# A change to a kernel

A Trainium2 kernel in raw Bass. Each change is traced through the code before it is run; then its result is given, and at the end why.

## The inputs

From the reference program:

~~~python
D_MODEL = 1024
BATCH = 1
SEQ = 1024
DEPTH = 2
DEC_BATCH = 8
DEC_SEQ = 1
PAST_LEN = 1024
PAGE_SIZE = 128
HEAD_DIM = 64
N_HEADS_EVEN = D_MODEL // HEAD_DIM
HEADS_A = N_HEADS_EVEN // 2
HEADS_B = N_HEADS_EVEN - HEADS_A
D_A = HEADS_A * HEAD_DIM
D_B = HEADS_B * HEAD_DIM
D_MIX_EVEN = D_A + D_B
P_EVEN = 3 * D_A + HEADS_A + 3 * D_B
SCALE = HEAD_DIM ** -0.5
ROPE_DIM = HEAD_DIM // 4
ROPE_THETA = 500000.0
Q_BLOCK = 128
DILATIONS = (1, 4, 16)
DIL_BAND = 128
WIN_MAX = DIL_BAND * max(DILATIONS)
CHUNK = 128
D_C = D_MODEL
C_GROUPS = 8
C_GROUP_DIM = D_C // C_GROUPS
D_FF = -(-8 * D_MODEL // (3 * 256)) * 256
N_EVEN = (DEPTH + 1) // 2
N_ODD = DEPTH // 2
NORM_EPS = 1e-6
kernel_name = 'fox_dilated_gmlp_hybrid_step'
~~~

The reference program's inputs, by name, type and shape:

~~~text
x_prompt: float32 [1, 1024, 1024]
x_sample: float32 [8, 1, 1024]
cache_a_k: float32 [1, 80, 128, 8, 64]
cache_a_v: float32 [1, 80, 128, 8, 64]
cache_a_logf: float32 [1, 80, 128, 8]
state_b_k: float32 [1, 8, 1024, 8, 64]
state_b_v: float32 [1, 8, 1024, 8, 64]
page_table: int32 [8, 8]
norm_mix: float32 [2, 1024]
norm_ffn: float32 [2, 1024]
w_in_even: float32 [1, 1024, 3080]
b_forget: float32 [1, 8]
g_q_a: float32 [1, 64]
g_k_a: float32 [1, 64]
g_q_b: float32 [1, 64]
g_k_b: float32 [1, 64]
w_out_even: float32 [1, 1024, 1024]
w_in_c: float32 [1, 1024, 2048]
g_v_c: float32 [1, 1024]
b_v_c: float32 [1, 1024]
w_spatial: float32 [1, 8, 128, 128]
b_spatial: float32 [1, 8, 128]
w_out_c: float32 [1, 1024, 1024]
w_gate_up: float32 [2, 1024, 5632]
w_down: float32 [2, 2816, 1024]
~~~

## The kernel

This version passes the check below. Parts that the changes do not touch are left out, as marked.

~~~python
from contextlib import ExitStack
import concourse.bass as bass
from concourse import mybir
ALU = mybir.AluOpType
ACT = mybir.ActivationFunctionType
AX = mybir.AxisListType.X
F32 = mybir.dt.float32
F32R = mybir.dt.float32r
BF16 = mybir.dt.bfloat16
I32 = mybir.dt.int32
P = 128
D = 1024
KT = D // P
SEQ = 1024
NS = 8
T = NS + SEQ
# ... lines 17 to 22 left out
GF = 2
STEPS = FT // GF
HN = 258
HT = 2 * HN
HALVES = (HT, 0)
# ... lines 28 to 32 left out
BLOCKS = [(0, NS + 3 * P), (NS + 3 * P, 3 * P), (NS + 6 * P, 2 * P)]
NB = len(BLOCKS)
RAW = 2
SPL = 6
# ... lines 37 to 56 left out
        self.sem, self.start = sem, start
    def wait(self, eng, value):
        if not isinstance(value, int) or value > 0:
            eng.wait_ge(self.sem, value + self.start)
# ... lines 61 to 66 left out
def build(nc, a):
    with ExitStack() as ctx:
# ... lines 69 to 96 left out
        xT = place("xT", [P, KT, T])
        xh_memory = used[0]
        Xh = place("Xh", [P, KT, T], F32R)
        Xl = place("Xl", [P, KT, T], F32R)
# ... lines 101 to 104 left out
        stage_memory = used[0]
        def at(name, memory, shape, dt=F32):
            return nc.alloc_sbuf_tensor_at(name, shape, dt, offset=memory)
        BW = BLOCKS[0][1]
        unit_memory = (overlay + 31) // 32 * 32 + 4 * 1024 * RAW
        high_memory, low_memory = unit_memory, unit_memory + 4 * 1024 * SPL
        TILE = 4 * HT
        side_memory = stage_memory + 12 * TILE
        TA = at("TA", stage_memory, [P, 12, HT], F32R)
        TBh = at("TBh", high_memory + 4096, [P, 3, HT], F32R)
        TBl = at("TBl", low_memory + 4096, [P, 3, HT], F32R)
        xTr = at("xTr", xt_memory, [P, KT, T], F32R)
        TBf = at("TBf", lfp_memory, [P, HT], F32R)
        TBe = at("TBe", side_memory + 23808, [P, HT], F32R)
        acc_all = at("acc_all", side_memory, [P, T])
        acc_sq = [acc_all[:, c0:c0 + n] for c0, n in BLOCKS]
        quarters = [[at(f"quarters{h}{j}", m, [P, 2 * HT]) for j, m in enumerate(
# ... lines 122 to 127 stand in the diff
        held_all = at("held", side_memory + 17632, [P, 4, HN])
        held = [held_all[:, j, :] for j in range(4)]
        s4 = at("s4", side_memory + 21760, [P, 512])
        rawu = [at(f"rawu{j}", side_memory + 4096 * j, [P, 1024]) for j in range(2)]
        rawg = raw
        PLACES = (6, 7, 8, 9, 10, 0, 1)
        Rh = [at(f"Rh{q}", high_memory + 2048 * x, [P, 512], F32R)[:, :] for q, x in enumerate(PLACES)]
        Rl = [at(f"Rl{q}", low_memory + 2048 * x, [P, 512], F32R)[:, :] for q, x in enumerate(PLACES)]
        s1 = at("s1", high_memory + 2048 * 11, [P, 512])
        s2 = at("s2", low_memory + 2048 * 11, [P, 512])
        first_s1 = at("first_s1", side_memory + 19712, [P, 512])
        first_s2 = at("first_s2", side_memory + 23808, [P, 512])
        rawh_all = at("rawh", (overlay + 31) // 32 * 32, [P, 2, HT])
        rawh = [rawh_all[:, j, :] for j in range(2)]
        early_raw = [s1, s2, at("early_raw2", (overlay + 31) // 32 * 32 + 2 * TILE, [P, 512])]
        late_raw = [at("late_raw0", side_memory + 25152, [P, 512]), at("late_raw1", lfp_memory, [P, 512]), at("late_raw2", high_memory, [P, 512])]
        late_ring = [[at(f"late_ring{q}{x}", side_memory + 4128 + 4096 * q + 2048 * x, [P, 512], F32R)[:, :] for x in range(2)] for q in range(3)]
        norm_end = stage_memory + 17248
        used[0] = norm_end
        def t_tile(low, h, q):
            if h == 0:
                return TA[:, 6 * low + q, :]
            if q < 3:
                return (TBl if low else TBh)[:, q, :]
            if q < 5:
                return xTr[:, 2 * low + q + 1, HALVES[0]:HALVES[0] + HT]
            return (TBe if low else TBf)[:, :]
# ... lines 155 to 174 left out
        fT = place("fT", [HEADS, T])
        cneg = place("cneg", [HEADS, SEQ])
        lf_t = [place(f"lf_t{j}", [P, TT, HEADS]) for j in range(4)]
        used[0] = stage_memory
# ... lines 179 to 181 left out
        VM_EARLY = at("VM_EARLY", stage_memory, [P, 6, D])
        VM_LATE = at("VM_LATE", side_memory + 4128, [P, 2, D])
        vs = at("vs", side_memory + 12320, [NS, D])
        ug = [at("ug0", side_memory + 25152, [P, BLOCKS[0][1]])]
        used[0] = lfp_memory
        Xv = nc.alloc_sbuf_tensor_at("Xv", [P, KT, STACK], F32R, offset=lfp_memory)
        assert KT * STACK <= BLOCKS[0][1]
        ug.append(place("ug1", [P, BLOCKS[0][1]]))
# ... lines 190 to 192 left out
        bvrep = at("bvrep", side_memory + 4128, [P, D])
        bsrow = at("bsrow", side_memory + 8224, [1, D])
        used[0] = side_memory + 16416
# ... lines 196 to 200 left out
        assert used[0] <= side_memory + 16960
        wT = at("wT", side_memory + 16960, [P, KT, P])
        RT = at("RT", side_memory + 21056, [P, KT, P])
        wsp = at("wsp", side_memory + 21056, [P, D])
        yt = [at(f"yt{j}", m, [P, D]) for j, m in enumerate(
            [low_memory] + [x + 4096 * y for y in (5, 4) for x in (low_memory, high_memory)]
# ... lines 207 to 214 left out
        KR = 6
# ... lines 216 to 278 left out
        h_dram = nc.dram_tensor("h_dram", (2, FT, P, HT), F32).ap()
# ... lines 280 to 301 left out
        def load_unit(sp, n, slot, src, shape):
            positive_wait(sp, split_done, n - RAW + 1)
            dst = raw[slot % RAW][:, :]
            if shape:
                dst = dst.rearrange("p (a b) -> p a b", a=shape)
            with nc.allow_non_contiguous_dma("512-byte and longer runs"):
                return sp.dma_start(dst, src).then_inc(raw_in[slot % RAW], 16)
# ... lines 309 to 324 left out
        def split_unit(pool, n, slot, released):
# ... lines 326 to 330 left out
            pool.tensor_tensor(l[:, :], r[:, :], h[:, :].bitcast(F32), ALU.subtract).then_inc(split_done, 1)
# ... lines 332 to 340 left out
        def remainder_unit(pool, n):
            pool.wait_ge(split_high, n + 1)
            pool.tensor_tensor(Wl[n % SPL][:, :], early_home(n)[:, :], Wh[n % SPL][:, :].bitcast(F32),
                               ALU.subtract).then_inc(split_done, 1)
# ... lines 345 to 356 left out
        def norm_square(act, s, t, b, m):
            c0, n = BLOCKS[b]
            s["summed"].wait(act, t - 1)
            square = (sq_late if s is NORMS[2] else sq)[t % 2]
            act.activation(square[:, 0:n], xT[:, m, c0:c0 + n], ACT.Square).then_inc(s["squared"].sem, 1)
        def late_bank(t):
            return 6 + t % 2
        def late_square(act, s, t, b, m):
            c0, n = BLOCKS[b]
            s["root"].wait(act, NB - 1)
            s["summed"].wait(act, t - 1)
            act.activation(ps[:, late_bank(t), 0:n], xT[:, m, c0:c0 + n], ACT.Square).then_inc(s["squared"].sem, 1)
        def last_square(act, s, t, b, m):
            c0, n = BLOCKS[b]
            s["summed"].wait(act, NB * KT - 6)
            act.activation(sq[t % 2][:, 0:n], xT[:, m, c0:c0 + n], ACT.Square).then_inc(s["squared"].sem, 1)
# ... lines 373 to 415 left out
        def gain_high(act, s, g, h, m):
            c = half_columns(h)
            act.activation(Xh[:, m, c], xT[:, m, c], ACT.Copy, scale=gains[:, g, m:m + 1]).then_inc(s["high"].sem, 1)
        def gain_low(dve, s, g, h, m):
            c = half_columns(h)
            s["high"].wait(dve, KT * h + m + 1)
            dve.scalar_tensor_tensor(Xl[:, m, c], xT[:, m, c], gains[:, g, m:m + 1], Xh[:, m, c].bitcast(F32),
                                     ALU.mult, ALU.subtract).then_inc(s["low_dve"].sem, 1)
# ... lines 424 to 490 left out
        def forget_products(pe, b):
            c0, w = BLOCKS[b]
# ... lines 493 to 495 left out
            chain(ps[:, 7, 0:w], unit_products(BASE_FG, c0, w)).then_inc(f_ps, 1)
# ... lines 497 to 506 left out
        def input_low(eng, tt):
            r, t0 = token_rows(tt), token_columns(tt)
            eng.wait_ge(x_high, tt + 1)
            eng.tensor_tensor(Xl[:, :, t0:t0 + r], hx[tt % 2][:, :, 0:r], Xh[:, :, t0:t0 + r].bitcast(F32),
                              ALU.subtract).then_inc(x_low_dve if tt < X_DVE else x_low_pool, 1)
# ... lines 512 to 529 left out
        def input_high(act, tt):
            r, t0 = token_rows(tt), token_columns(tt)
            act.wait_ge(x_scaled, tt + 1)
            act.activation(Xh[:, :, t0:t0 + r], hx[tt % 2][:, :, 0:r], ACT.Copy).then_inc(x_high, 1)
# ... lines 534 to 543 left out
        def input_scale(dve, tt):
# ... lines 545 to 549 left out
            dve.tensor_tensor(hx[tt % 2][:, :, 0:r], ps[:, bank:bank + 2, :].rearrange("p b (m t) -> p (b m) t", m=4)[:, :, 0:r],
                              gains[:, 0, :].unsqueeze(2).to_broadcast([P, KT, r]), ALU.mult).then_inc(x_scaled, 1)
# ... lines 552 to 604 left out
        def in_store(act, i, c, tt, q):
            r = token_rows(tt)
            dst = qkv_sample[c][i] if tt == 0 else qkv_prompt[c][i, (tt - 1) * P:tt * P, :]
            act.wait_ge(z_done, i * NZT + q + 1)
            act.dma_start(dst, zt[q % NZ][0:r, :]).then_inc(z_out[q % NZ], 16)
# ... lines 610 to 680 left out
        def in_dve(dve):
# ... lines 682 to 746 left out
            dve.tensor_tensor(Xs[:, :, LOW_ROW:STACK], hx[0][:, :, 0:NS], Xh[:, :, 0:NS].bitcast(F32), ALU.subtract).then_inc(stack_in, 1)
            dve.wait_ge(split_high, 2)
            dve.tensor_tensor(Wl[1][:, :], raw_first[1][:, :], Wh[1][:, :].bitcast(F32), ALU.subtract).then_inc(first_low, 1)
            input_scale(dve, 1)
            dve.wait_ge(split_high, 4)
            dve.tensor_tensor(Wl[3][:, :], raw_first[3][:, :], Wh[3][:, :].bitcast(F32), ALU.subtract).then_inc(first_low, 1)
# ... lines 753 to 764 left out
        def forget_copy(dve, b):
            c0, w = BLOCKS[b]
            dve.wait_ge(f_ps, b + 1)
            dve.tensor_copy(fT[:, c0:c0 + w], ps[0:HEADS, 7, 0:w]).then_inc(f_out, 1)
        def forget_scores(dve):
# ... lines 770 to 773 left out
            dve.tensor_tensor(lf_t[2][:, :, :], z, rstd[:, :].unsqueeze(2).to_broadcast([P, TT, HEADS]), ALU.mult).then_inc(x_rstd, 1)
            dve.wait_ge(x_rstd, TT + 1)
            dve.tensor_tensor(lf_t[0][:, :, :], lf_t[2][:, :, :], bf[:, :].unsqueeze(1).to_broadcast([P, TT, HEADS]), ALU.add).then_inc(lg, 1)
            dve.wait_ge(lg, 1)
            dve.scalar_tensor_tensor(lf_t[1][:, :, :], lf_t[0][:, :, :], -1.0, lf_t[0][:, :, :], ALU.mult, ALU.max).then_inc(lg, 1)
        def forget_logs(dve):
            dve.wait_ge(lg_a, 2)
            dve.scalar_tensor_tensor(lft[:, :, :], lf_t[0][:, :, :], 0.0, lf_t[3][:, :, :], ALU.min, ALU.subtract).then_inc(lg, 1)
# ... lines 782 to 785 left out
        def forget_operands(dve):
            dve.tensor_tensor(ustr[:, :], ones[:, :], tri[:, :], ALU.subtract)
            dve.tensor_tensor(lnd[:, :, :], lft[0:NS, 0, :].unsqueeze(1).to_broadcast([NS, NS, HEADS]),
                              ident[0:NS, 0:NS].unsqueeze(2).to_broadcast([NS, NS, HEADS]), ALU.mult).then_inc(lg, 1)
# ... lines 790 to 882 left out
        PAIRS = 8
        STEPS_OF_PAIR = 5
        NUNIT = STEPS_OF_PAIR * PAIRS
        QK_AT = {0: 0, 1: 1, 2: 2, 3: 3}
        PARTS = [(512, 1024), (256, 512), (0, 256)]
# ... lines 888 to 900 left out
        def slots(u):
            lo = sum(len(unit(v)[1]) for v in range(u - u % STEPS_OF_PAIR, u))
            return lo, lo + len(unit(u)[1])
        def pieces(u, c):
            tiles = unit(u)[1]
# ... lines 906 to 961 left out
        def load_first_bias(eng, part):
            lo, hi = PARTS[part]
            eng.dma_start(bias[:, :, lo:hi], c_dram[0:2, lo:hi].partition_broadcast(P)).then_inc(bias_in[part], 16)
# ... lines 965 to 972 left out
        def load_pair_values(eng, it, part):
            lo, hi = ((0, 4), (4, 8))[part]
            grp, cols = it // 4, slice(it % 4 * P, (it % 4 + 1) * P)
            positive_wait(eng, pv_ps, STEPS_OF_PAIR * (it - 1) + (0, 4)[part])
            eng.dma_start(pair_values(it, lo, hi),
                          a["v_prompt"][grp, lo * P:hi * P, cols].rearrange("(t p) e -> p t e", p=P)).then_inc(v_in[part], 16)
        def att_sp(sp):
            def load_key(it, j):
                n = LOG * it + j
                positive_wait(sp, log_done, n - KR + 1)
                dst = kring[j % KR]
# ... lines 984 to 988 left out
                if j == LOG - 1:
                    sp.dma_start(dst[P // 2:P // 2 + NS, :], a["k_sample"][1]).then_inc(kring_in[j % KR], 16)
            def load_values(it, tiles):
                for j in tiles:
                    positive_wait(sp, values_ps, it)
                    cached_rows(sp, it, j, a["cache_a_v"], a["state_b_v"], ring[:, ring_slot(j), :]).then_inc(ring_in[VALUE_ORDER.index(j) // 2], 16)
# ... lines 995 to 1023 left out
        def att_pool(pool):
# ... lines 1025 to 1039 left out
            def split_out(u):
                it, tiles = unit(u)
                n = len(tiles)
                of_tiles = slice(tiles[0], tiles[-1] + 1, max(1, tiles[-1] - tiles[0]))
                high = Xh[:, it, NS:].rearrange("p (t q) -> p t q", q=P)[:, of_tiles, :]
# ... lines 1045 to 1047 left out
                pool.tensor_tensor(high, out, zeros[:, :].unsqueeze(2).to_broadcast([P, n, P]), ALU.add).then_inc(o_high, 1)
                pool.wait_ge(o_high, u + 1)
                pool.tensor_tensor(low, out, high.bitcast(F32), ALU.subtract).then_inc(o_low, 1)
# ... lines 1051 to 1078 left out
        def att_pe(pe):
            def scores(u, c):
                it, tiles = unit(u)
# ... lines 1082 to 1135 left out
            def window(u):
# ... lines 1137 to 1141 left out
                it, tiles = unit(u)
# ... lines 1143 to 1211 left out
        def att_act(act):
            def numerators(u, h):
                if u >= NUNIT:
                    return
                lo = slots(u)[0]
# ... lines 1217 to 1267 left out
        def att_dve(dve):
            def step(ins):
                ins.then_inc(dch, 1)
            def biased(u, c):
                if u >= NUNIT:
                    return
                it, tiles = unit(u)
# ... lines 1275 to 1281 left out
                lo = slots(u)[0]
                for i, qt, c0, c1, at_ in pieces(u, c):
                    n, s0 = P * (qt + 1), first_block(u, i) * P
                    for h in range(2):
                        row = bias_home(it)[:, h, c0:c1] if it < PAIRS // 2 else dist[:, SEQ - n + c0:SEQ - n + c1]
# ... lines 1287 to 1290 left out
                        dve.tensor_tensor_reduce(S2[h][u % 2][:, s0 + c0:s0 + c1], ps[:, 2 * (x % 2) + h, at_:at_ + c1 - c0], row, -SCALE, start,
                                                 ALU.add, ALU.min, accum_out=least[:, lo + i, h:h + 1]).then_inc(s_biased, 1)
            def reciprocals(u):
                if not 0 <= u < NUNIT:
                    return
                lo, hi = slots(u)
                dve.wait_ge(p_done, 2 * u + 2)
                dve.reciprocal(rl[:, lo:hi, :], lsum[:, lo:hi, :]).then_inc(rl_done, 1)
# ... lines 1299 to 1335 left out
            def sample_mask(it, u):
# ... lines 1337 to 1339 left out
                dve.scalar_tensor_tensor(MV[:, :].rearrange("p (h e) -> p h e", h=HEADS),
                                         ps[:, 7, :].rearrange("p (h e) -> p h e", h=HEADS), wl_[:, 0:1],
                                         hmask[:, 0:HEADS].unsqueeze(2).to_broadcast([P, HEADS, HD]), ALU.mult, ALU.mult).then_inc(dmask, 1)
# ... lines 1343 to 1346 left out
            def samples_out():
                dve.wait_ge(osamp, NS)
                dve.tensor_copy(Xh[:, :, 0:NS], oS[:, :, :]).then_inc(osamp, 1)
                dve.wait_ge(osamp, NS + 1)
                dve.tensor_tensor(Xl[:, :, 0:NS], oS[:, :, :], Xh[:, :, 0:NS].bitcast(F32), ALU.subtract).then_inc(osamp, 1)
# ... lines 1352 to 1363 left out
            for u in range(-2, NUNIT):
# ... lines 1365 to 1375 left out
                tiles = log_tiles(u)
                biased(u + 2, 1)
                for sample, tile in tiles:
                    log_sum(sample, tile)
                if tiles and tiles[-1][1] == LOG - 1:
                    sample_logits(tiles[-1][0])
# ... lines 1382 to 1401 left out
        def narrow_unit(pe, base, order, j, ps_done, ps_free, input_done, bank_free, within=None):
            b, m = order[j]
            n = base + m
            c0, w = BLOCKS[b]
# ... lines 1406 to 1412 left out
            chain(ps[:, j % 6, 0:w], unit_products(n, c0, w), within).then_inc(ps_done.sem, 1)
# ... lines 1414 to 1416 left out
        def narrow_pe(pe, base, order, ps_done, ps_free, norm, input_done, bank_free, first=0):
            for j, (b, m) in enumerate(order):
# ... lines 1419 to 1430 left out
                pe.wait_ge(*ATT_DONE)
        def out_narrow(pe, j):
            narrow_unit(pe, BASE_OUT, ORDER_OUT, j, op_ps, op_free, lambda b: outputs_ready(pe, b),
                        lambda j: pe.wait_ge(s_biased, ALL_BIASED))
        TAIL = NB * KT - 6
        def residual_dve(dve, order, ps_done, ps_free, norm, f, g):
            def add(j):
                b, m = order[j]
                c0, w = BLOCKS[b]
                ps_done.wait(dve, j + 1)
                x = xT[:, m, c0:c0 + w]
# ... lines 1442 to 1449 stand in the diff
                (low_dve if c in LOW_DVE else low_pool)(dve, f, "G", 0, c)
            first = last_of_block(order, LAST_BLOCKS[0]) + 2
            for j in range(first):
                add(j)
# ... lines 1454 to 1464 stand in the diff
            norm["rstd"].wait(dve, 2)
# ... lines 1466 to 1511 stand in the diff
                ps_free.wait(act, j + 1)
                norm_square(act, norm, j, b, m)
            def late(j):
                b, m = order[j]
                ps_free.wait(act, j + 1)
                if j < NB * KT - 2:
                    late_square(act, norm, j, b, m)
                else:
                    last_square(act, norm, j, b, m)
            first = last_of_block(order, LAST_BLOCKS[0]) + 2
# ... lines 1522 to 1524 left out
            rest = list(range(first, TAIL))
            for j in range(4):
                early_high(act, f, j)
                if len(rest) > 1:
                    square(rest.pop(0))
            for j in rest:
# ... lines 1531 to 1536 left out
            high(act, f, "G", 0, 0)
# ... lines 1538 to 1540 left out
            high(act, f, "G", 0, 1)
# ... lines 1542 to 1545 left out
            high(act, f, "G", 0, 2)
# ... lines 1547 to 1549 left out
            high(act, f, "G", 0, 3)
            operand_high(act, f, 0, 2, 2)
            operand_high(act, f, 0, 2, 3)
            high(act, f, "G", 0, 4)
# ... lines 1554 to 1558 left out
            high(act, f, "G", 0, 5)
            late(TAIL + 5)
            high(act, f, "G", 0, 6)
        def residual_pool(pool, base, order, norm, f):
            def add(j):
                b, m = order[j]
                norm_add(pool, norm, j, b, m == 0)
# ... lines 1566 to 1571 left out
            else:
                for j in range(begun):
                    add(j)
                split_ahead(pool, base + 6)
                for j in range(begun, begun + 2):
                    add(j)
                split_ahead(pool, base + 7)
                for j in range(begun + 2, TAIL):
                    add(j)
        SUM_ORDER = (1, 2, 5, 4)
        LOW_DVE = (1, 2, 4)
# ... lines 1583 to 1589 stand in the diff
        BANK_OF = (0, 1, 3, 2)
        TILE_OF = ((0, 0), (0, 1), (1, 1), (1, 0))
        DOWNS = 4 * FT
        LAST_UNIT = 3 * FT
        WEIGHTS_AHEAD = 3
        LAST_BANKS = (1, 3, 5, 7, 0, 2, 4, 6)
        def layer_of(f):
            return FFN.index(f)
        def is_last(i):
            return isinstance(i, int) and i == STEPS - 1
        def raws_of(kind, i):
# ... lines 1601 to 1610 left out
        def high(act, f, kind, i, c):
            if c in SUM_ORDER:
                f["sums"].wait(act, i * 8 + 4 * KINDS[kind] + SUM_ORDER.index(c) + 1)
# ... lines 1614 to 1622 left out
        def low_pool(pool, f, kind, i, c):
            f["w_high"].wait(pool, in_place(kind, i, c))
            pool.tensor_tensor(Rl[c][:, :], source(kind, i, c), Rh[c][:, :].bitcast(F32), ALU.subtract).then_inc(f["low_pool"].sem, 1)
        def low_dve(dve, f, kind, i, c):
            f["w_high"].wait(dve, in_place(kind, i, c))
            dve.tensor_tensor(Rl[c][:, :], source(kind, i, c), Rh[c][:, :].bitcast(F32), ALU.subtract).then_inc(f["low_dve"].sem, 1)
        def sums(dve, f, kind, i):
# ... lines 1630 to 1638 left out
            dve.tensor_tensor(x2[:, :], x1[:, :], a0[:, 0:512], ALU.subtract).then_inc(f["sums"].sem, 1)
            dve.tensor_tensor(a1[:, 0:512], a0[:, 0:512], a1[:, 0:512], ALU.subtract).then_inc(f["sums"].sem, 1)
            f["sums"].wait(dve, done + 2)
            dve.tensor_tensor(s4[:, :], a0[:, 512:1024], x2[:, :], ALU.subtract).then_inc(f["sums"].sem, 1)
        def scaled(dve, f, g, h, m, out, lo, hi):
            c = slice(HALVES[h] + lo, HALVES[h] + hi)
            dve.scalar_tensor_tensor(out, xT[:, m, c], gains[:, g, m:m + 1], acc_all[:, c], ALU.mult, ALU.mult).then_inc(f["x_sum"].sem, 1)
        def quarter(h, j, first, count=1):
            return quarters[h][j][:, first * HN:(first + count) * HN]
        def ready_columns(h):
            return EARLY if h == 0 else HT
        def operand_early(dve, f, g, j):
            q = quarters[0][j]
            scaled(dve, f, g, 0, j, q[:, EARLY:HT], EARLY, HT)
            scaled(dve, f, g, 0, 4 + j, q[:, HT + EARLY:2 * HT], EARLY, HT)
        def early_columns(low, j):
            return (Xl if low else Xh)[:, 4 + j, BLOCKS[2][0]:T]
# ... lines 1656 to 1682 stand in the diff
                return X[:, j, c0 + phase * HN:c0 + (phase + 1) * HN]
            if phase == 2:
                return t_tile(low, h, 4 + j // 2)[:, j % 2 * HN:(j % 2 + 1) * HN]
            return t_tile(low, h, j) if phase == 4 else X[:, 4 + j, c0:c0 + ready_columns(h)]
        def operand_source(h, j, phase):
            if phase < 3:
                return quarter(h, j, 0)
            return quarter(h, j, 0, 2) if phase == 4 else quarters[h][j][:, HT:HT + ready_columns(h)]
        def tile_row(h, phase, k):
            return ENDS[h][k] if phase == 4 else k
        def operand_high(act, f, h, phase, k):
            j = tile_row(h, phase, k)
# ... lines 1695 to 1711 stand in the diff
                t = operand(low, h, j, 2) if c == 2 else t_tile(low, h, j)
                return t if c == 2 else t[:, HN:HT] if c == 5 else t[:, 0:HN]
            row, col = {0: (j, 0), 1: (j, HN), 3: (4 + j, 0), 4: (4 + j, HN)}[c]
            return X[:, row, c0 + col:c0 + col + HN]
        def gate(h, x):
            t, n = TILE_OF[x]
            return xT[:, 2 * h + t, HALVES[0] + n * HN:HALVES[0] + (n + 1) * HN]
        def loop_steps(eng, step):
            step(0)
            with eng.Fori(1, STEPS - 1) as i:
                step(i)
# ... lines 1723 to 1735 left out
        def hidden_slot(p, t):
# ... lines 1737 to 1741 left out
            else:
                return [t_tile(low, 0, q - 2) if q < 8 else t_tile(low, 1, q - 8) for low in (0, 1)]
            return [X[:, m, c] for X in (Xh, Xl)]
# ... lines 1745 to 1751 left out
        def down_low(pool, f, n):
            f["w_high"].wait(pool, 14 * STEPS + n + 1)
            h, l = weight_ring(n)
            pool.tensor_tensor(l, weight_raw(n)[:, :], h.bitcast(F32), ALU.subtract).then_inc(f["low_pool"].sem, 1)
        def hidden_high(act, f, p, t):
# ... lines 1757 to 1762 left out
            act.activation(hidden_slot(p, t)[0], rawh[k % 2][:, :], ACT.Copy).then_inc(f["x_hi"].sem, 1)
        def hidden_low(dve, f, p, t):
            k = FT * p + t
            f["x_hi"].wait(dve, 44 + k + 1)
            h, l = hidden_slot(p, t)
            dve.tensor_tensor(l, rawh[k % 2][:, :], h.bitcast(F32), ALU.subtract).then_inc(f["x_lo"].sem, 1)
        def evacuation(u):
            return LAST_BANKS if u == 3 else tuple(range(8))
        def down_add(dve, f, u, k):
            (p, g), x = divmod(u, 2), evacuation(u)[k]
            f["dn_done"].wait(dve, 8 * u + k + 1)
            dst = xT[:, 4 * g + x // 2, HALVES[p] + x % 2 * HN:HALVES[p] + (x % 2 + 1) * HN]
            dve.tensor_tensor(dst, ps[:, x, 0:HN], dst, ALU.add).then_inc(f["dn_add"].sem, 1)
        def ffn_pe(pe, f, norm, ps_done, ps_free, asides, behind):
            def product(i, grp, c):
                w, h = divmod(grp, 2)
                kind = "GU"[w]
                if h == 0:
                    if c in LOW_DVE:
                        f["low_dve"].wait(pe, i * 6 + 3 * w + LOW_DVE.index(c) + 1)
                    else:
                        f["low_pool"].wait(pe, i * 8 + 4 * w + LOW_POOL.index(c) + 1)
                if kind == "G" and is_first(i):
                    f["x_lo"].wait(pe, BEGUN[h] + 4 * PHASES[c])
# ... lines 1787 to 1817 left out
            def ready(n):
                u, t = divmod(n, FT)
                f["low_pool"].wait(pe, 8 * STEPS + n + 1)
                if u % 2 == 0:
                    f["x_lo"].wait(pe, 44 + FT * (u // 2) + t + 1)
# ... lines 1823 to 1865 left out
        def ffn_act(act, f, norm, beside):
            def step(i):
                def copied(grp, at):
                    f["gu_ps"].wait(act, i * GU + 7 * grp + at + 1)
                    f["comb"].wait(act, i * 28 + 7 * grp - (4, 5)[at])
                    act.activation(held[at][:, :], ps[:, 4 * (grp % 2) + at, 0:HN], ACT.Copy).then_inc(f["copied"].sem, 1)
                def silu(h, x):
# ... lines 1873 to 1877 left out
                    act.activation(gate(h, x), ps[:, 4 * h + BANK_OF[x], 0:HN], ACT.Silu).then_inc(f["silu"].sem, 1)
                copied(0, 0)
                copied(0, 1)
                if is_first(i):
# ... lines 1882 to 1884 left out
                    for phase in range(3):
                        for k in range(4):
                            operand_high(act, f, 1, phase, k)
# ... lines 1888 to 1890 left out
                    high(act, f, "U", i, 0)
# ... lines 1892 to 1894 left out
                    high(act, f, "U", i, 1)
                    for x in range(4):
                        silu(0, x)
                else:
# ... lines 1899 to 1901 left out
                    high(act, f, "U", i, 0)
                    copied(1, 1)
                    high(act, f, "U", i, 1)
                high(act, f, "U", i, 2)
                silu(1, 0)
                high(act, f, "U", i, 3)
                silu(1, 1)
                high(act, f, "U", i, 4)
                high(act, f, "U", i, 5)
                silu(1, 2)
                high(act, f, "U", i, 6)
# ... lines 1913 to 1916 left out
                if not is_last(i):
                    high(act, f, "G", i + 1, 0)
                copied(3, 1)
                if not is_last(i):
                    for c in range(1, 7):
                        high(act, f, "G", i + 1, c)
# ... lines 1923 to 1928 left out
        def ffn_dve(dve, f, norm, g, beside):
            def step(i):
                def early(grp):
# ... lines 1932 to 1935 left out
                    dve.tensor_tensor(held[2][:, :], ps[:, o + 2, 0:HN], held[0][:, :], ALU.add).then_inc(f["comb"].sem, 1)
# ... lines 1937 to 1939 left out
                def first_out(grp):
                    o = 4 * (grp % 2)
                    f["gu_ps"].wait(dve, i * GU + 7 * grp + 4)
                    dve.tensor_tensor(ps[:, o, 0:HN], ps[:, o, 0:HN], held[0][:, :], ALU.add).then_inc(f["comb"].sem, 1)
                def second_out(grp):
# ... lines 1945 to 1947 left out
                    dve.tensor_tensor(ps[:, o + 1, 0:HN], ps[:, o + 1, 0:HN], held[3][:, :], ALU.add).then_inc(f["comb"].sem, 1)
                def third_out(grp):
                    o = 4 * (grp % 2)
                    f["gu_ps"].wait(dve, i * GU + 7 * grp + 6)
                    dve.tensor_tensor(held[2][:, :], ps[:, o + 3, 0:HN], held[2][:, :], ALU.add).then_inc(f["comb"].sem, 1)
                    f["comb"].wait(dve, i * 28 + 7 * grp + 5)
                    dve.tensor_tensor(ps[:, o + 3, 0:HN], ps[:, o + 3, 0:HN], held[3][:, :], ALU.add).then_inc(f["comb"].sem, 1)
                def fourth_out(grp):
                    o = 4 * (grp % 2)
                    f["gu_ps"].wait(dve, i * GU + 7 * grp + 7)
                    dve.tensor_tensor(ps[:, o + 2, 0:HN], ps[:, o + 2, 0:HN], held[2][:, :], ALU.add).then_inc(f["comb"].sem, 1)
                def gated(h, x):
                    f["comb"].wait(dve, i * 28 + 7 * (2 + h) + READY[x])
                    f["silu"].wait(dve, i * 8 + 4 * h + x + 1)
# ... lines 1962 to 1978 stand in the diff
                    norm_rstd(dve, norm, NB - 1)
                    norm["rstd"].wait(dve, NB)
# ... lines 1981 to 2023 stand in the diff
                    sums(dve, f, "U", i)
                    early(0)
                    first_out(0)
                    second_out(0)
                    third_out(0)
                    fourth_out(0)
                    early(1)
                low_dve(dve, f, "U", i, 1)
                first_out(1)
                low_dve(dve, f, "U", i, 2)
# ... lines 2034 to 2088 left out
        def load_ffn(sp, f, layer, ps_free, beside):
# ... lines 2090 to 2103 left out
            def store(i, h):
                dst = h_dram[h, bass.ds(i * GF, GF)].rearrange("t p c -> p t c")
                f["hid"].wait(sp, i * 8 + 4 * h + 4)
                sp.dma_start(dst, xT[:, 2 * h:2 * h + 2, half_columns(0)]).then_inc(f[f"h_out{h}"].sem, 16)
# ... lines 2108 to 2116 left out
            def load_hidden(p, t):
# ... lines 2118 to 2120 left out
                else:
                    f["x_lo"].wait(sp, 44 + k - 1)
# ... lines 2123 to 2164 left out
        def mixing_sp(sp, n):
# ... lines 2166 to 2172 left out
            if n == LAST_UNIT + 4:
                FFN[0]["x_lo"].wait(sp, 44 + 2 * FT)
# ... lines 2175 to 2203 left out
        def mixing_dve(dve, f, n):
            if n == MIX_AT:
                for half in range(2):
                    dve.wait_ge(G["wr_ps"], half + 1)
                    dve.tensor_tensor(wT[:, 4 * half:4 * half + 4, :], ps[:, 6 + half, :].rearrange("p (g t) -> p g t", g=4),
                                      tri[:, :].unsqueeze(1).to_broadcast([P, 4, P]), ALU.mult).then_inc(G["wt_done"], 1)
# ... lines 2210 to 2232 left out
        def to_gmlp_act(act, f):
# ... lines 2234 to 2240 left out
            norm["high"].wait(act, 2 * KT)
            f["low_pool"].wait(act, 8 * STEPS + DOWNS)
            act.activation(Xv[:, :, 0:NS], Xh[:, :, 0:NS].bitcast(F32), ACT.Copy).then_inc(stack_in, 1)
            act.activation(Xv[:, :, NS:LOW_ROW], zeros[:, :].unsqueeze(2).to_broadcast([P, KT, LOW_ROW - NS]), ACT.Copy).then_inc(stack_in, 1)
            round_unit(act, BASE_V + 4)
            round_unit(act, BASE_V + 5)
        def to_gmlp_dve(dve, f):
# ... lines 2248 to 2256 left out
            dve.tensor_copy(Xv[:, :, LOW_ROW:STACK], Xl[:, :, 0:NS].bitcast(F32)).then_inc(stack_in, 1)
# ... lines 2258 to 2279 left out
        def gmlp_pe(pe, norm):
            for c in range(2):
                for idx, tt in enumerate(V_TILES):
# ... lines 2283 to 2287 left out
                    if q < V_BANKS:
                        FFN[0]["dn_add"].wait(pe, 24 + LAST_BANKS.index(q) + 1)
# ... lines 2290 to 2298 left out
            def u_block(j):
                b, m = ORDER_NARROW[j]
                n = BASE_U + m
                c0, w = BLOCKS[b]
# ... lines 2303 to 2307 left out
                chain(ps[:, j % 6, 0:w], unit_products(n, c0, w)).then_inc(G["u_ps"], 1)
# ... lines 2309 to 2337 left out
        def gmlp_act(act, norm):
# ... lines 2339 to 2348 left out
            for c in range(2):
                for idx, tt in enumerate(V_TILES):
                    q, r = c * TT + idx, token_rows(tt)
                    cols = slice(c * DH, (c + 1) * DH)
                    dst = vs[:, cols] if tt == 0 else mixed(tt - 1, tt, cols)[:, 0, :]
# ... lines 2354 to 2370 left out
            def high(b, m):
# ... lines 2372 to 2375 left out
                lo = NS + t0 * P
# ... lines 2377 to 2390 left out
        def gmlp_dve(dve, norm):
# ... lines 2392 to 2395 left out
            for b in range(NB):
                norm["root"].wait(dve, b + 1)
                dve.reciprocal(acc_sq[b][:, 0:BLOCKS[b][1]], acc_sq[b][:, 0:BLOCKS[b][1]]).then_inc(norm["rstd"].sem, 1)
# ... lines 2399 to 2435 left out
            dve.tensor_tensor(vsT[:, :, :], msT[:, :, :], bv[:, :].unsqueeze(2).to_broadcast([P, KT, NS]), ALU.add).then_inc(G["vs_done"], 1)
# ... lines 2437 to 2446 left out
            def low(b, m):
                t0, t1 = (0, 3, 6, 8)[b:b + 2]
                lo = NS + t0 * P
                dve.wait_ge(G["yh"], KT * b + m + 1)
                if b == 0:
                    dve.tensor_tensor(Xl[:, m, 0:NS], msT[:, m, :], Xh[:, m, 0:NS].bitcast(F32), ALU.subtract)
                dve.tensor_tensor(Xl[:, m, lo:lo + (t1 - t0) * P].rearrange("p (t q) -> p t q", q=P),
                                  mixed(t0, t1, slice(m * P, (m + 1) * P)),
                                  Xh[:, m, lo:lo + (t1 - t0) * P].bitcast(F32).rearrange("p (t q) -> p t q", q=P),
                                  ALU.subtract).then_inc(G["yl"], 1)
# ... lines 2457 to 2531 left out
        def late_act(act):
            for x in range(len(LATE_TILES)):
                if x not in BY_DVE:
                    dst, src = late_tile(act, x)
                    act.activation(dst, src, ACT.Copy).then_inc(fin_act, 1)
        def late_dve(dve, f):
            for k in range(8):
                down_add(dve, f, 3, k)
            for x in BY_DVE:
                dst, src = late_tile(dve, x)
                dve.tensor_copy(dst, src).then_inc(fin_dve, 1)
        def late_store(sp):
            with nc.allow_non_contiguous_dma("2048-byte rows"):
                for x, (tt, half) in enumerate(LATE_TILES):
                    if x in BY_DVE:
                        sp.wait_ge(fin_dve, BY_DVE.index(x) + 1)
# ... lines 2548 to 2555 left out
        def _(sp):
# ... lines 2557 to 2561 left out
            with nc.allow_non_contiguous_dma("small constants, once"):
# ... lines 2563 to 2567 left out
                for dst, src in ((cs[:, :, :, :], a["c_rope"]),
# ... lines 2569 to 2578 left out
                    sp.dma_start(dst, src).then_inc(const_in, 16)
# ... lines 2580 to 2623 left out
        def _(pool):
# ... lines 2625 to 2627 left out
            pool.tensor_tensor(Xs[:, :, NS:LOW_ROW], zeros[:, :].unsqueeze(2).to_broadcast([P, KT, LOW_ROW - NS]),
                               zeros[:, :].unsqueeze(2).to_broadcast([P, KT, LOW_ROW - NS]), ALU.add).then_inc(stack_in, 1)
            for n in (0, 2):
# ... lines 2631 to 2633 left out
                pool.tensor_tensor(Wl[n][:, :], raw_first[n][:, :], Wh[n][:, :].bitcast(F32), ALU.subtract).then_inc(
# ... lines 2635 to 2663 left out
        def _(pe):
# ... lines 2665 to 2675 left out
        def _(act):
# ... lines 2677 to 2686 left out
        def _(dve):
# ... lines 2688 to 2699 left out
def shape_constants():
# ... lines 2701 to 2719 left out
    row = np.arange(P)[:, None] % 32
# ... lines 2721 to 2750 left out
~~~

## The check

Each version is built for the chip and then run in the instruction-level simulator with its race detector on. The run must end, and the outputs must be finite and agree with the reference within bounds. A version can fail by a data race, a semaphore race, a deadlock, NaN or inf, wrong values, a read of memory that it has not written, or a refusal by the build. The simulator fills memory that was never written with NaN and refuses most reads of bytes that still belong to an earlier tile.

## Change 1, to the kernel above

~~~diff
--- before.py
+++ after.py
@@ -122,6 +122,10 @@
             [side_memory + 4128, side_memory + 8256] + (
                 [stage_memory, stage_memory + 6 * TILE] if h == 0 else [side_memory + 12384, high_memory + 4096]))]
             for h in range(2)]
+        quarter_runs = [[((0, 1), at("quarter_run00", side_memory + 4128, [P, 2, 2 * HT])),
+                         ((2, 3), at("quarter_run01", stage_memory, [P, 2, 6 * HT]))],
+                        [((0, 1, 2), at("quarter_run10", side_memory + 4128, [P, 3, 2 * HT])),
+                         ((3,), at("quarter_run11", high_memory + 4096, [P, 1, 2 * HT]))]]
         sq = [at(f"sq{j}", side_memory + 12384 + 4 * BW * j, [P, BW]) for j in range(2)]
         sq_late = [at(f"sq_late{j}", stage_memory + 4 * BW * j, [P, BW]) for j in range(2)]
         root = [at(f"root{j}", side_memory + 15520 + 4 * BW * j, [P, BW]) for j in range(2)]
@@ -1442,8 +1446,10 @@
                 dve.tensor_tensor(x, ps[:, j % 6, 0:w], x, ALU.add).then_inc(ps_free.sem, 1)
             def late(j):
                 late_add(dve, norm, j, order[j][0])
-            def low(phase, k):
-                operand_low(dve, f, 0, phase, k)
+            def low(phase, js):
+                operand_low(dve, f, 0, phase, js)
+            def second_rows(j):
+                operand_second_rows(dve, f, g, 0, j)
             def rows(j):
                 operand_rows(dve, f, g, 0, j)
             def weight_low(c):
@@ -1454,11 +1460,12 @@
             norm_rstd(dve, norm, 0)
             norm["rstd"].wait(dve, 1)
             rest = list(range(first, TAIL - 1))
-            for j in range(4):
-                operand_early(dve, f, g, j)
-                if rest:
-                    add(rest.pop(0))
-                early_low(dve, f, j)
+            for js in RUNS[0]:
+                for j in js:
+                    operand_early(dve, f, g, j)
+                    if rest:
+                        add(rest.pop(0))
+                early_low(dve, f, js)
             add(TAIL - 1)
             sums(dve, f, "G", 0)
             norm_rstd(dve, norm, 1)
@@ -1466,46 +1473,38 @@
             rows(0)
             rows(1)
             add(TAIL)
-            low(0, 0)
+            low(0, (0, 1))
             rows(2)
-            low(0, 1)
             late(TAIL)
             add(TAIL + 1)
             rows(3)
-            low(0, 2)
-            operand_first(dve, f, g, 0, 0)
-            low(0, 3)
+            second_rows(0)
+            low(0, (2, 3))
+            second_rows(1)
+            operand_first(dve, f, 0, (0, 1))
             weight_low(0)
-            operand_first(dve, f, g, 0, 1)
-            low(1, 0)
             late(TAIL + 1)
             add(TAIL + 2)
-            operand_first(dve, f, g, 0, 2)
-            low(1, 1)
-            operand_first(dve, f, g, 0, 3)
-            low(1, 2)
+            second_rows(2)
+            second_rows(3)
+            operand_first(dve, f, 0, (2, 3))
+            low(1, (0, 1))
             weight_low(1)
             late(TAIL + 2)
             add(TAIL + 3)
-            operand_second(dve, f, 0, 0)
-            low(1, 3)
-            operand_second(dve, f, 0, 1)
-            low(2, 0)
+            operand_second(dve, f, 0, (0, 1))
+            low(1, (2, 3))
+            operand_second(dve, f, 0, (2, 3))
             weight_low(2)
-            operand_second(dve, f, 0, 2)
-            low(2, 1)
-            operand_second(dve, f, 0, 3)
-            low(2, 2)
+            low(2, (0, 1))
             late(TAIL + 3)
             add(TAIL + 4)
             weight_low(3)
-            low(2, 3)
-            low(3, 0)
-            low(3, 1)
+            low(2, (2, 3))
+            low(3, (0, 1))
             weight_low(4)
             add(TAIL + 5)
-            low(3, 2)
-            low(3, 3)
+            low(3, (2, 3))
         def residual_act(act, order, ps_free, norm, f):
             def square(j):
                 b, m = order[j]
@@ -1583,7 +1582,8 @@
         LOW_POOL = (0, 3, 5, 6)
         KINDS = {"G": 0, "U": 1}
         BEFORE = {0: BASE_OUT, 1: BASE_OC}
-        ENDS = ((2, 3, 0, 1), (3, 2, 0, 1))
+        ENDS = ((2, 3, 0, 1), (3, 0, 1, 2))
+        RUNS = [tuple(js for js, _ in quarter_runs[h]) for h in range(2)]
         PHASES = {0: 1, 1: 2, 2: 3, 3: 4, 4: 4, 5: 5, 6: 5}
         BEGUN, MADE, EARLY = (4, 24), (8, 32), BLOCKS[2][0] - HALVES[0]
         READY = (3, 4, 6, 7)
@@ -1656,27 +1656,47 @@
         def early_high(act, f, j):
             f["x_sum"].wait(act, 2 * j + 2)
             act.activation(early_columns(0, j), quarters[0][j][:, HT + EARLY:2 * HT], ACT.Copy).then_inc(f["x_hi"].sem, 1)
-        def early_low(dve, f, j):
-            f["x_hi"].wait(dve, j + 1)
-            dve.tensor_tensor(early_columns(1, j), quarters[0][j][:, HT + EARLY:2 * HT], early_columns(0, j).bitcast(F32),
-                              ALU.subtract).then_inc(f["x_lo"].sem, 1)
+        def quarter_run(h, js, lo, hi):
+            for tiles, run in quarter_runs[h]:
+                if js[0] in tiles:
+                    return run[:, js[0] - tiles[0]:js[-1] - tiles[0] + 1, lo:hi]
+        def early_low(dve, f, js):
+            f["x_hi"].wait(dve, js[-1] + 1)
+            high, low = (X[:, 4 + js[0]:4 + js[-1] + 1, BLOCKS[2][0]:T] for X in (Xh, Xl))
+            dve.tensor_tensor(low, quarter_run(0, js, HT + EARLY, 2 * HT), high.bitcast(F32), ALU.subtract).then_inc(f["x_lo"].sem, len(js))
         def operand_rows(dve, f, g, h, j):
             n = ready_columns(h)
             scaled(dve, f, g, h, j, quarters[h][j][:, 0:n], 0, n)
-        def operand_first(dve, f, g, h, j):
+        def operand_second_rows(dve, f, g, h, j):
             n = ready_columns(h)
             scaled(dve, f, g, h, 4 + j, quarters[h][j][:, HT:HT + n], 0, n)
-            f["x_lo"].wait(dve, BEGUN[h] + j + 1)
-            dve.tensor_tensor(quarter(h, j, 0), quarter(h, j, 1), quarter(h, j, 0), ALU.subtract).then_inc(f["x_sum"].sem, 1)
-        def operand_second(dve, f, h, j):
+        def quarters_less(dve, f, h, js, out, minuend):
+            dst = quarter_run(h, js, out * HN, (out + 1) * HN)
+            dve.tensor_tensor(dst, quarter_run(h, js, minuend * HN, (minuend + 1) * HN), dst, ALU.subtract).then_inc(f["x_sum"].sem, len(js))
+        def operand_first(dve, f, h, js):
+            f["x_lo"].wait(dve, BEGUN[h] + js[-1] + 1)
+            f["x_sum"].wait(dve, MADE[h] + js[-1] + 1)
+            quarters_less(dve, f, h, js, 0, 1)
+        def operand_second(dve, f, h, js):
             f["x_sum"].wait(dve, MADE[h] + 12)
-            f["x_lo"].wait(dve, BEGUN[h] + 4 + j + 1)
-            dve.tensor_tensor(quarter(h, j, 0), quarter(h, j, 3), quarter(h, j, 0), ALU.subtract).then_inc(f["x_sum"].sem, 1)
-        def operand_ends(dve, f, h, k):
+            f["x_lo"].wait(dve, BEGUN[h] + 4 + js[-1] + 1)
+            quarters_less(dve, f, h, js, 0, 3)
+        def operand_ends(dve, f, h, js):
+            quarters_less(dve, f, h, js, 1, 3)
+            f["x_lo"].wait(dve, BEGUN[h] + 8 + js[-1] + 1)
+            quarters_less(dve, f, h, js, 0, 2)
+        def scaled_in_run(h, j):
+            tiles = [js for js in RUNS[h] if j in js][0]
+            return MADE[h] + 4 + 2 * tiles[0] + (j - tiles[0]) + 1
+        def first_in_run(h, j):
+            tiles = [js for js in RUNS[h] if j in js][0]
+            return MADE[h] + 4 + 2 * (tiles[-1] + 1)
+        def ends_in_run(h, k):
             j = ENDS[h][k]
-            dve.tensor_tensor(quarter(h, j, 1), quarter(h, j, 3), quarter(h, j, 1), ALU.subtract).then_inc(f["x_sum"].sem, 1)
-            f["x_lo"].wait(dve, BEGUN[h] + 8 + j + 1)
-            dve.tensor_tensor(quarter(h, j, 0), quarter(h, j, 2), quarter(h, j, 0), ALU.subtract).then_inc(f["x_sum"].sem, 1)
+            tiles = [js for js in RUNS[h] if j in js][0]
+            return MADE[h] + 16 + 2 * (ENDS[h].index(tiles[-1]) + 1)
+        def second_in_run(h, j):
+            return MADE[h] + 12 + [js for js in RUNS[h] if j in js][0][-1] + 1
         def operand(low, h, j, phase):
             X, c0 = (Xl if low else Xh), HALVES[h]
             if phase < 2:
@@ -1695,17 +1715,30 @@
             if h == 1 and phase == 0 and k == 0:
                 f["x_moved"].wait(act, 16)
                 act.wait_ge(w_used, BEFORE[layer_of(f)] + KT)
-            f["x_sum"].wait(act, MADE[h] + (k + 1, 2 * k + 6, k + 13, 2 * k + 5, 2 * k + 18)[phase])
-            if phase == 4 and k > 1:
+            f["x_sum"].wait(act, (MADE[h] + k + 1, first_in_run(h, k), second_in_run(h, k), scaled_in_run(h, k), ends_in_run(h, k))[phase])
+            if phase == 4 and k > 1 - h:
                 f["x_lo"].wait(act, BEGUN[h] + 17)
             act.activation(operand(0, h, j, phase), operand_source(h, j, phase), ACT.Copy).then_inc(f["x_hi"].sem, 1)
-        def operand_low(dve, f, h, phase, k):
-            j = tile_row(h, phase, k)
-            f["x_hi"].wait(dve, BEGUN[h] + 4 * phase + k + 1)
-            if phase == 4 and k > 1:
-                f["x_lo"].wait(dve, BEGUN[h] + 18)
-            dve.tensor_tensor(operand(1, h, j, phase), operand_source(h, j, phase), operand(0, h, j, phase).bitcast(F32),
-                              ALU.subtract).then_inc(f["x_lo"].sem, 1)
+        def operand_run(low, h, js, phase):
+            X, c0, j0, j1 = (Xl if low else Xh), HALVES[h], js[0], js[-1] + 1
+            if phase < 2:
+                return X[:, j0:j1, c0 + phase * HN:c0 + (phase + 1) * HN]
+            if phase == 3:
+                return X[:, 4 + j0:4 + j1, c0:c0 + ready_columns(h)]
+            if phase == 2:
+                row = t_tile(low, h, 4 + j0 // 2).rearrange("p (x n) -> p x n", x=2)
+                return row[:, j0 % 2:j0 % 2 + len(js), :]
+            if h == 0:
+                return TA[:, 6 * low + j0:6 * low + j1, :]
+            return (TBl if low else TBh)[:, j0:j1, :] if j1 < 4 else t_tile(low, h, 3).unsqueeze(1)
+        def operand_low(dve, f, h, phase, js):
+            last = ENDS[h].index(js[-1]) if phase == 4 else js[-1]
+            f["x_hi"].wait(dve, BEGUN[h] + 4 * phase + last + 1)
+            if phase == 4 and ENDS[h].index(js[0]) > 0:
+                f["x_lo"].wait(dve, BEGUN[h] + (18, 17)[h])
+            lo, hi = (0, HN) if phase < 3 else (HT, HT + ready_columns(h)) if phase == 3 else (0, HT)
+            dve.tensor_tensor(operand_run(1, h, js, phase), quarter_run(h, js, lo, hi), operand_run(0, h, js, phase).bitcast(F32),
+                              ALU.subtract).then_inc(f["x_lo"].sem, len(js))
         def factor(low, h, c, j):
             c0, X = HALVES[h], Xl if low else Xh
             if c in (2, 5, 6):
@@ -1962,17 +1995,13 @@
                     dve.tensor_tensor(gate(h, x), ps[:, 4 * h + BANK_OF[x], 0:HN], gate(h, x), ALU.mult).then_inc(f["hid"].sem, 1)
                 middle = not is_last(i)
                 if is_first(i):
-                    def low(h, phase, k):
-                        operand_low(dve, f, h, phase, k)
-                    operand_ends(dve, f, 0, 0)
-                    operand_ends(dve, f, 0, 1)
-                    low(0, 4, 0)
-                    operand_ends(dve, f, 0, 2)
-                    low(0, 4, 1)
-                    operand_ends(dve, f, 0, 3)
-                    low(0, 4, 2)
+                    def low(phase, *js):
+                        operand_low(dve, f, 1, phase, js)
+                    operand_ends(dve, f, 0, (2, 3))
+                    operand_ends(dve, f, 0, (0, 1))
+                    operand_low(dve, f, 0, 4, (2, 3))
                     low_pool(dve, f, "G", 0, 5)
-                    low(0, 4, 3)
+                    operand_low(dve, f, 0, 4, (0, 1))
                     low_pool(dve, f, "G", 0, 6)
                     f["low_dve"].wait(dve, 3)
                     early(0)
@@ -1981,43 +2010,34 @@
                     f["x_lo"].wait(dve, BEGUN[1])
                     operand_rows(dve, f, g, 1, 0)
                     operand_rows(dve, f, g, 1, 1)
-                    low(1, 0, 0)
                     operand_rows(dve, f, g, 1, 2)
-                    low(1, 0, 1)
                     dve.wait_ge(w_used, BEFORE[layer_of(f)] + KT)
                     operand_rows(dve, f, g, 1, 3)
-                    low(1, 0, 2)
-                    operand_first(dve, f, g, 1, 0)
-                    low(1, 0, 3)
-                    operand_first(dve, f, g, 1, 1)
-                    low(1, 1, 0)
-                    operand_first(dve, f, g, 1, 2)
-                    low(1, 1, 1)
-                    operand_first(dve, f, g, 1, 3)
-                    low(1, 1, 2)
+                    low(0, 0, 1, 2)
+                    operand_second_rows(dve, f, g, 1, 0)
+                    low(0, 3)
+                    operand_second_rows(dve, f, g, 1, 1)
+                    operand_second_rows(dve, f, g, 1, 2)
+                    operand_first(dve, f, 1, (0, 1, 2))
+                    operand_second_rows(dve, f, g, 1, 3)
+                    operand_first(dve, f, 1, (3,))
                     first_out(0)
-                    low(1, 1, 3)
-                    operand_second(dve, f, 1, 0)
-                    operand_second(dve, f, 1, 1)
-                    low(1, 2, 0)
-                    operand_second(dve, f, 1, 2)
-                    low(1, 2, 1)
-                    operand_second(dve, f, 1, 3)
-                    low(1, 2, 2)
+                    low(1, 0, 1, 2)
+                    operand_second(dve, f, 1, (0, 1, 2))
+                    low(1, 3)
+                    operand_second(dve, f, 1, (3,))
                     second_out(0)
-                    low(1, 2, 3)
-                    for k in range(4):
-                        low(1, 3, k)
+                    low(2, 0, 1)
+                    low(2, 2)
+                    low(2, 3)
+                    low(3, 0, 1, 2)
+                    low(3, 3)
                     third_out(0)
-                    operand_ends(dve, f, 1, 0)
-                    operand_ends(dve, f, 1, 1)
-                    low(1, 4, 0)
-                    operand_ends(dve, f, 1, 2)
-                    low(1, 4, 1)
-                    operand_ends(dve, f, 1, 3)
-                    low(1, 4, 2)
+                    operand_ends(dve, f, 1, (3,))
+                    operand_ends(dve, f, 1, (0, 1, 2))
+                    low(4, 3)
                     fourth_out(0)
-                    low(1, 4, 3)
+                    low(4, 0, 1, 2)
                     early(1)
                     sums(dve, f, "U", i)
                 else:
~~~

### Trace

1. Hunks in order.
 - H1: new views `quarter_runs` over the bytes of `quarters`.
 - H2/H3/H4 (`residual_dve`): `low`, `early_low`, `operand_first` and `operand_second` take tuples of rows. `second_rows` becomes separate. The order is regrouped.
 - H5: `ENDS[1]` becomes (3,0,1,2), and `RUNS` is added.
 - H6: the helpers are rewritten. `x_sum` and `x_lo` are incremented by `len(js)`, and threshold functions are added.
 - H7: `operand_high` thresholds, `operand_run`, `operand_low`.
 - H8/H9 (`ffn_dve`): calls regrouped for h=0 ends and all of h=1.

2. Do the views name the same bytes? HT=516, so TILE=2064 bytes and a quarter is 4128 bytes.
 - Run00 starts at side+4128 with row stride 4128, so row 1 is at side+8256, equal to quarter 1.
 - Run01 starts at stage with rows of 6*HT, stride 12384 = 6*TILE, so its row 1 is quarter 3. It ends at stage+12*TILE, which is `side_memory`.
 - Run10 has rows at side+4128, +8256 and +12384. Run11 is at high+4096.
 All of them agree with `quarters`.

3. `x_sum` for h=0, from MADE=8 after four `operand_early` calls of two increments each.
 - rows give 9..12, and second_rows(0),(1) give 13,14. first(0,1) gives 16.
 - second_rows(2),(3) give 17,18, and first(2,3) gives 20.
 - second gives 22 and 24. ends(2,3) gives 28 and ends(0,1) gives 32, which equals MADE[1].
 ACT thresholds: `first_in_run` gives 16 and 20. `scaled_in_run` gives 13,14,17,18. `second_in_run` gives 22,24. `ends_in_run` gives 28 for k=0,1 and 32 for k=2,3. Every one matches.

4. `x_sum` for h=1, from 32.
 - rows give 33..36 and second_rows(0..2) give 37..39. first(0,1,2) gives 42, second_rows(3) 43 and first(3) 44.
 - second gives 47 and 48. ends(3) gives 50 and ends(0,1,2) gives 56.
 Thresholds: first 42,42,42,44; scaled 37,38,39,43; second 47 and 48; ends with k=0 is 50 and with k=1..3 is 32+16+8=56. These match too.

5. `x_lo`: four early increments give BEGUN[0]=4, and five phases of four give 24=BEGUN[1], then 44. The PE waits `BEGUN[h] + 4 * PHASES[c]` fall on phase ends, which the grouped increments reach exactly. A wait for 21 or 22 is met by the one step from 20 to 22. The increments are all in one DVE stream, so no competing engine meets them. Is an increment of 2 or 3 legal on a compute instruction? The Trainium skill's overview says compute semaphores go by 1, beside the rule of 16 for DMA. No stated refusal by the builder supports treating a larger add as an error, so this stays the residual risk.

6. Same-engine read after write: the Trainium skill's VectorE page warns that the DRAIN does not make it safe.
 - `operand_first` reads q1, written by rows. The new `f["x_sum"].wait(dve, MADE[h] + js[-1] + 1)` asks 10 and 12, then 35 and 36, covering the rows of each group.
 - `operand_second` waits MADE+12 = 20 or 44, which covers every first and every second row.
 - `operand_ends` first reads q1 and q3, already covered by that wait. Its second instruction reads q0 from operand_second. `x_lo` at BEGUN+8+js[-1]+1 follows phase 2's low, which follows ACT's high, which waited for that second.
 - Each low waits for the last row's `x_hi`, and ACT increments in row order, so all rows of the group are covered.

7. Writes over live readers. `operand_first` changes q0 only after the phase 0 lows: (0,1) asks x_lo 6, issued; (2,3) asks 8, issued. `operand_second` asks 10 and 12, after low(1,(0,1)) and low(1,(2,3)). For h=1 it asks 31 and 32, after low(1,0,1,2) and low(1,3). Each is issued before its wait.

8. Phase 4 aliasing, h=0. TA tiles 0,1 are quarter 2 and tiles 6,7 are quarter 3. High k=2 (j=0) writes tile 0 and asks x_lo 21, reached as 22 by low(2,3). Low(0,1) writes tiles 6,7 and asks 22. That low has read quarters 2,3, and the phase 3 readers are finished by 20. Run01's two rows skip tiles 2..5, so their access does not touch the phase 2 operands in tiles 4,5.

9. Phase 4 aliasing, h=1. TBh tiles 0,1 cover quarter 3 at high+4096. With the new order, k=1 is j=0. Does its high overwrite quarter 3 early? `k > 1 - h` holds for k=1, so it waits 41, which only low(4,3) reaches. Low(4,0,1,2) has ENDS index 1>0 and waits 41 as well. The changed `ENDS` is thus matched by the changed condition.

10. Shapes. Phase 2 h=0 (2,3): tile 5 as [P,2,258] against [P,2,0:258]. Phase 3: [P,2,260]. Phase 4 h=1 (3,): `unsqueeze(1)` gives [P,1,516] against Run11's [P,1,516]; (0,1,2): TBh/TBl [P,3,516]. Early: [P,2,256] against 776:1032. All are SBUF operands on DVE with at most three dims.

11. Deadlock in `residual_dve`. early_low((0,1)) needs early_high(1), which sits behind ACT's square(first). That needs the first add, issued before. low(0,(2,3)) needs x_sum 12, reached at rows(3). Before late(TAIL+1) the first calls for 0,1 are done, as before the change. Before late(TAIL+2) all firsts are done. Before late(TAIL+3) all seconds are done. Hence any ACT high that the old code could place ahead of those squares still finds its input. weight_low(1) comes after x_sum 20, weight_low(2) after 24. ACT's exact order is partly left out, but at each of these points DVE has produced at least what the old order had.

12. Deadlock in `ffn_dve`. ends(2,3) and ends(0,1) come first, then low(2,3) waits x_hi 22, which needs only 28. Low(0,1) asks x_hi 24; ACT's k=2 asks x_lo 21, already met. For h=1, low(0,0,1,2) asks x_hi 27, after rows(2). low(0,3) asks 28, after rows(3). low(4,3) asks 41, needing x_sum 50, issued. low(4,0,1,2) asks 44: ACT needs 56 and x_lo 41, both issued. first_out(0) waits gu_ps 4 and later outs up to 7, all group 0 products with h=0 factors complete at x_lo 24. No cycle appears.

13. Moved early writes for h=1. rows(2) writes side+12384..16512, over sq and root. It follows `norm["rstd"].wait(dve, NB)` and x_lo 24. rows(3) still follows the `w_used` wait, and second_rows(3) comes after it. low(0,...) writes Xl after `x_hi`, whose ACT side waited `x_moved` and `w_used`.

14. Weighing: counts, aliasing and order close. The riskiest access is the h=1 high of j=0 into TBh over quarter 3, closed by `if phase == 4 and k > 1 - h`. What remains is the multi-increment and ACT lines left out. The forecast is a pass.

Verdict before the run: it passes the check (chance of passing: 83 in 100).

### Result

The version read memory that it had not written, or went out of bounds.

~~~text
RuntimeError: Attempt to read data for sbuf tensor quarter_run00_92 (id: 50) accessed memory that's potentially conflicting with
  - quarters00_84 (line 107, 
~~~

## Trying a fix

The message, cut after "line 107", refuses a read through quarter_run00 because its bytes still belong to quarters00. `operand_early` writes `quarters[0][j]` through the separate `quarters` tensors; the changed `early_low` reads the same bytes through `quarter_run(0, js, HT + EARLY, 2 * HT)`. Waits and addresses agree, but the writer's tensor differs from the reader's. The change set this off by allocating `quarter_runs` beside `quarters`. The slip recurs: rows are written through `quarters` and read by `quarters_less` and `operand_low`, while `quarters_less` results are read by ACT through `quarter` and `operand_source`, for both halves. A repair must give each quarter one tensor for all these uses. Deriving `quarters` as slices of `quarter_runs` mends every printed use at once and keeps the grouped instructions, as `acc_sq` slices `acc_all`.

~~~diff
--- before.py
+++ after.py
@@ -119,12 +119,9 @@
         acc_all = at("acc_all", side_memory, [P, T])
         acc_sq = [acc_all[:, c0:c0 + n] for c0, n in BLOCKS]
-        quarters = [[at(f"quarters{h}{j}", m, [P, 2 * HT]) for j, m in enumerate(
-            [side_memory + 4128, side_memory + 8256] + (
-                [stage_memory, stage_memory + 6 * TILE] if h == 0 else [side_memory + 12384, high_memory + 4096]))]
-            for h in range(2)]
         quarter_runs = [[((0, 1), at("quarter_run00", side_memory + 4128, [P, 2, 2 * HT])),
                          ((2, 3), at("quarter_run01", stage_memory, [P, 2, 6 * HT]))],
                         [((0, 1, 2), at("quarter_run10", side_memory + 4128, [P, 3, 2 * HT])),
                          ((3,), at("quarter_run11", high_memory + 4096, [P, 1, 2 * HT]))]]
+        quarters = [[run[:, j - tiles[0], 0:2 * HT] for tiles, run in quarter_runs[h] for j in tiles] for h in range(2)]
         sq = [at(f"sq{j}", side_memory + 12384 + 4 * BW * j, [P, BW]) for j in range(2)]
         sq_late = [at(f"sq_late{j}", stage_memory + 4 * BW * j, [P, BW]) for j in range(2)]
~~~

Each quarter is now written and read through its run tensor, at the same addresses and with unchanged counts and waits. The main risk is `quarter_run01`: its declared rows span the `TA` tiles, though its accesses name only tiles 0, 1, 6 and 7. A check using the whole span rather than the accessed bytes could report a conflict with tiles 2 to 5. Increments above one and left-out ACT lines also remain risks. A pass is likelier than not. Chance of passing: 76 in 100.

The patched version passed the check.

The pass confirms that one tensor per quarter satisfies the check, and that the wide span of `quarter_run01` and the increments by `len(js)` raise no refusal there. The patch only quiets the check: by the code, addresses, order and waits are those of the failing version, which was not run on a chip, nor was the patched one. It gives up nothing of the change. No other printed place needs mending.

## Why change 1 failed

The deciding rule comes from the stated check and the message: the simulator ties written bytes to the tensor that wrote them, and refuses most reads of them through another allocation, even at equal addresses.

Before the change, `early_low`, `operand_first` and `operand_low` read through `quarters`, the same tensors that `scaled` wrote. By the code, a chip would read the same bytes in both versions, so this fault harms nothing there.

The trace in hindsight. Step 2 went wrong. It asked "Do the views name the same bytes?", computed the offsets correctly, and closed with "All of them agree with `quarters`". It took equal bytes to be enough. H1 shows a second `at(...)` allocation beside the old one, `scaled` writes through `quarters[h][j]`, and `early_low` reads through `quarter_run`. Those three places, set against the stated refusal to read bytes that belong to an earlier tile, showed the fault before the run.

Step 10 checked shape, dims and memory of the new operands but never who had written them under that name. Step 14 then ranked a byte-level aliasing risk first and left the new names out.

Step 11 ends with "DVE has produced at least what the old order had". That holds for `x_sum` but not for `x_lo`, which stands at 8, 10 and 14 before `late(TAIL + 1)`, `late(TAIL + 2)` and `late(TAIL + 3)`, against 9, 11 and 15 in the old order. The patched version keeps this order and passes, so this slip did not cause the failure.

Step 13 gives rows(2) the bytes side+12384 to 16512. `operand_rows` writes only 516 columns, up to 14448, which lies within `sq`. The rest, with `root`, is written by `operand_second_rows(dve, f, g, 1, 2)`, later in the same stream.

Step 6 says that q1 was written by rows. For h=0 `operand_rows` writes only the columns below `EARLY` = 260, so two columns of q1 are its own and the other 256 come from `operand_early`. Those writes are counted in the first 8 of `x_sum`, so the waits for 10 and 12 cover them too.

The counts of steps 3 and 4 recount correctly. The increments by `len(js)` that step 5 left open are also in the patched version, so that doubt is closed for this check; it settles nothing about a chip.

To carry over. When a change adds a second allocation over bytes that an older tensor still names, find for each read through either name that the last write of its bytes went through that same tensor. Matching addresses do not satisfy this simulator, while a slice of one tensor does.
